# A change to a kernel

A Trainium2 kernel in Tile for eight cores. Each change is traced through the code before it is run; then its result is given, and at the end why.

## The inputs

From the reference program:

~~~python
D_MODEL = 2048
BATCH = 1
SEQ = 256
DEPTH = 1
D_MIX = D_MODEL
RET_HEADS = 8
RET_DK = 128
RET_DV = 128
RET_QK_WIDTH = RET_HEADS * RET_DK
RET_WIDTH = RET_HEADS * RET_DV
RET_CHUNK = 128
SWA_HEADS = 16
SWA_KV_HEADS = 2
SWA_HEAD_DIM = 64
SWA_WIDTH = SWA_HEADS * SWA_HEAD_DIM
SWA_KV_WIDTH = SWA_KV_HEADS * SWA_HEAD_DIM
WINDOW = 128
MEM_LEN = 256
XA_HEADS = 4
XA_HEAD_DIM = D_MODEL // XA_HEADS
D_FF = 5632
ROPE_THETA = 10000.0
EPS = 1e-6
IN_SIZES = [RET_QK_WIDTH, RET_QK_WIDTH, RET_WIDTH, RET_WIDTH, SWA_WIDTH, SWA_KV_WIDTH, SWA_KV_WIDTH]
IN_COLS = sum(IN_SIZES)
IN_SPLITS = [int(v) for v in np.cumsum(IN_SIZES)[:-1]]
kernel_name = "hymba_retention_swa_macaron_block"
_drawn_inputs = setup_float32
def setup_float32(seed: int = 0) -> dict:
    key = jax.random.key(0)
    ks = jax.random.split(key, 24)
    f32 = jnp.float32
    L, D = DEPTH, D_MODEL
    def w(k, shape, fan_in):
        return jax.random.normal(k, shape, f32) * (fan_in ** -0.5)
    def gain(k, shape):
        return 1.0 + 0.02 * jax.random.normal(k, shape, f32)
    return {
        "x": jax.random.normal(ks[0], (BATCH, SEQ, D), f32),
        "mem": jax.random.normal(ks[1], (BATCH, MEM_LEN, D), f32),
        "ffn1_norm": gain(ks[2], (L, D)),
        "ffn1_w_gate": w(ks[3], (L, D, D_FF), D),
        "ffn1_w_up": w(ks[4], (L, D, D_FF), D),
        "ffn1_w_down": w(ks[5], (L, D_FF, D), D_FF),
        "mix_norm": gain(ks[6], (L, D)),
        "w_in": w(ks[7], (L, D, IN_COLS), D),
        "ret_gn_gain": gain(ks[8], (L, RET_WIDTH)),
        "swa_sinks": 0.5 * jax.random.normal(ks[9], (L, SWA_HEADS), f32),
        "w_out": w(ks[10], (L, D_MIX, D), D_MIX),
        "xa_norm": gain(ks[11], (L, D)),
        "mem_norm": gain(ks[12], (L, D)),
        "xa_wq": w(ks[13], (L, D, D), D),
        "xa_wkv": w(ks[14], (L, D, 2 * D), D),
        "xa_wo": w(ks[15], (L, D, D), D),
        "ffn2_norm": gain(ks[16], (L, D)),
        "ffn2_w_gate": w(ks[17], (L, D, D_FF), D),
        "ffn2_w_up": w(ks[18], (L, D, D_FF), D),
        "ffn2_w_down": w(ks[19], (L, D_FF, D), D_FF),
        "final_norm": gain(ks[20], (D,)),
    }
def setup_float32(seed=0):
    import zlib
    import numpy as np
    out = dict(_drawn_inputs(seed))
    spreads = {}
    factors = {'ffn1_norm': 5.414,
     'mix_norm': 3.41,
     'ret_gn_gain': 7.801,
     'swa_sinks': 62.656,
     'xa_norm': 8.0,
     'mem_norm': 8.0,
     'ffn2_norm': 7.964,
     'final_norm': 8.242}
    for name, (base, spread) in spreads.items():
        noise = np.random.default_rng([zlib.crc32(name.encode()), seed]).standard_normal(out[name].shape)
        drawn = base * np.exp(spread * noise) if base else spread * noise
        out[name] = __import__('jax').numpy.asarray(drawn.astype(out[name].dtype))
    for name, factor in factors.items():
        out[name] = (out[name] * factor).astype(out[name].dtype)
    return out
def setup_inputs():
    return {k: jnp.asarray(v).astype(jnp.bfloat16) for k, v in setup_float32(0).items()}
~~~

## The kernel

This version passes the check below. Parts that the changes do not touch are left out, as marked.

~~~python
import numpy as np
import ml_dtypes
from concourse import mybir
import concourse.bass as bass
from concourse.expressions import smin
from concourse.replica_groups import get_cc_xor_peer_info
G8 = [list(range(8))]
G2 = [[0, 1], [2, 3], [4, 5], [6, 7]]
BF = mybir.dt.bfloat16
F16 = mybir.dt.float16
F32 = mybir.dt.float32
AF = mybir.ActivationFunctionType
ALU = mybir.AluOpType
AX = mybir.AxisListType
ET = mybir.EngineType
EPS = 1e-6
DUMP = None
def input_shard_spec():
    A = ("core_a", "core_b", "hbm")
    return {
        "ffn1_w_gate": (None, None, A),
        "ffn1_w_up": (None, None, A),
        "ffn1_w_down": (None, A, None),
        "ffn2_w_gate": (None, None, A),
# ... lines 25 to 36 left out
def make_tables():
    d = np.arange(128)
    pos = np.arange(256, dtype=np.float32)
    def rope_tab(dim):
        inv = (10000.0 ** (-np.arange(0, dim, 2, dtype=np.float32) / dim)).astype(np.float32)
        ang = pos[None, :] * inv[:, None]
        c, s = np.cos(ang), np.sin(ang)
        cc = np.concatenate([c, c], 0)
        ss = np.concatenate([-s, s], 0)
        return np.tile(cc, (128 // dim, 1)), np.tile(ss, (128 // dim, 1))
# ... lines 47 to 79 left out
def kernel(tc, ins, outs):
# ... lines 81 to 88 left out
    def dump(name, ap):
        if DUMP is not None:
            DUMP(name, ap)
    SYNC = mybir.DependencyInfo(mybir.DependencyClass.Sync, mybir.DependencyReason.DATA)
    clk = dict(pe=0.0, dma=0.0, last=None)
    def mm(o, lhsT, rhs, start=True, stop=True):
        clk["pe"] += o.free_size() * (0.00052 if lhsT.dtype != F32 else 0.0021)
        clk["last"] = nc.tensor.matmul(o, lhsT, rhs, start=start, stop=stop)
    def tr(o, src, eye):
        clk["pe"] += 0.066
        clk["last"] = nc.tensor.transpose(o, src, eye)
    def xdma(us, pre=0.8, post=1.4):
        clk["dma"] = max(clk["dma"], clk["pe"] + pre) + us
        return clk["dma"] + post
# ... lines 103 to 108 left out
    ):
        def ps(dt=F32, n=512, name="ps"):
            return pp.tile([128, n], dt, name=name, tag="ps")
        def at(shape, dt, name, tag=None, bufs=None):
            return ap.tile(list(shape), dt, name=name, tag=tag or name, bufs=bufs)
        def big(name, shape, dt):
            return at(shape, dt, name, "big8", 3)
        def s4(name, shape, dt):
            return at(shape, dt, name, "s4", 7)
        def hg4(name):
            return at((128, 16, 128), F16, name, "hg4", 4)
        def two(name, shape, dt):
            return at(shape, dt, name, "two", 2)
        def one(name, shape=(128, 256), dt=F32):
            return at(shape, dt, name, "one", 6)
        def half(name, shape=(128, 128), dt=F32):
            return at(shape, dt, name, "half", 12)
        def qtr(name, shape=(128, 128), dt=F16):
            return at(shape, dt, name, "qtr", 6)
        def col(name, n=2):
            return at((128, n), F32, name, "col", 32)
        xtok = big("xtok", [128, 2, 2048], BF)
        xv = ins["x"][0].rearrange("(t p) n -> p t n", p=128)
        eyeb = at([128, 128], BF, "eyeb")
# ... lines 133 to 145 left out
        CROW = (0, 128, 320, 448, 576, 256)
        GOFF = (0, 128, 768, 896, 1024)
        UOFF = (1152, 1280, 384, 512, 640)
        SEGS = (("gate", 0, 320, 0), ("up", 256, 448, 320), ("gate", 320, 384, 768), ("up", 0, 256, 1152))
        def gu_tile(n):
            return [wp.tile([128, 4, 1408], BF, name=f"{n}_w{q}", tag="wgu", bufs=4) for q in range(4)]
        def gu_load(W, n, k0, kn, seg):
            nm, lo, wd, dst = SEGS[seg]
            v = ins[f"{n}_w_{nm}"][0].rearrange("(k p) n -> p k n", p=128)
            kk = k0 % 4
            return nc.sync.dma_start(out=W[k0 // 4][:, kk : kk + kn, dst : dst + wd], in_=v[:, k0 : k0 + kn, lo : lo + wd])
        def w8(name, shape=(128, 16, 256)):
            return wp.tile(list(shape), BF, name=name, tag="w8", bufs=7)
# ... lines 159 to 175 left out
        def later(us, f):
            loads.append((us, f))
# ... lines 178 to 185 left out
        def ld_win(s, kc):
            if kc == 0:
                win[s] = w8(f"win{s}")
            return nc.sync.dma_start(out=win[s][:, 8 * kc : 8 * kc + 8], in_=wiv[:, 8 * kc : 8 * kc + 8, bass.ds(segoff[s], 256)])
# ... lines 190 to 201 left out
        def ld(key, f):
            def go():
                late[key], ins_ = f()
                return ins_
            return go
        def ld_mtok():
            t = big("mtok", [128, 2, 2048], BF)
            return t, nc.sync.dma_start(out=t[:], in_=ins["mem"][0].rearrange("(t p) n -> p t n", p=128))
        def ld_wkv(i):
            t = w8(f"wkv{i}")
            return t, nc.sync.dma_start(out=t[:], in_=ins["xa_wkv"][0].rearrange("(k p) n -> p k n", p=128)[:, :, bass.ds(pid * 256 + 2048 * i, 256)])
        def ld_wout():
            t = w8("wout")
            return t, nc.sync.dma_start(out=t[:], in_=ins["w_out"][0].rearrange("(k p) n -> p k n", p=128))
        def ld_wq():
            t = w8("wq", (128, 8, 512))
            return t, nc.sync.dma_start(out=t[:], in_=ins["xa_wq"][0].rearrange("(k p) n -> p k n", p=128))
        wov = ins["xa_wo"][0].rearrange("(k p) (s m c) -> p k s m c", p=128, s=8, m=2)
        def ld_wo(k):
            late[f"wo{k}"] = True
            if k == 0:
                late["wo"] = w8("wo", (128, 4, 1024))
            return nc.sync.dma_start(out=late["wo"][:, k].rearrange("p (s c) -> p s c", s=8), in_=wov[:, k, :, bass.ds(mm_, 1), :].rearrange("p s m c -> p s (m c)"))
        def ld_gu2(q, sg):
            late[f"gu{q}{sg}"] = True
            if q == 0 and sg == 0:
                late["f2W"] = gu_tile("f2")
            return gu_load(late["f2W"], "ffn2", 4 * q, 4, sg)
        def ld_dn2(c):
            late[f"dn{c}"] = True
            if c % 2 == 0:
                late[f"f2d{c // 2}"] = w8(f"f2d{c // 2}", (128, 2, 8, 256))
            t = late[f"f2d{c // 2}"]
            v = ins["ffn2_w_down"][0].rearrange("(r x) n -> x r n", x=704)
            if c < 5:
                return nc.sync.dma_start(out=t[:, c % 2], in_=v[CROW[c] : CROW[c] + 128])
            return nc.sync.dma_start(out=t[0:64, 1], in_=v[256:320])
        def gu2(qs, sgs=range(4)):
            for q in qs:
                for sg in sgs:
                    later(1.2, lambda q=q, sg=sg: ld_gu2(q, sg))
        later(3.2, ld("wk", lambda: ld_wkv(0)))
        gu2((0, 1))
        later(3.2, ld("wv", lambda: ld_wkv(1)))
        later(3.2, ld("wq", ld_wq))
        later(3.2, ld("wout", ld_wout))
        gu2((2,))
        for k in range(4):
            later(1.6, lambda k=k: ld_wo(k))
        gu2((3,))
        for c in range(6):
            later(1.6, lambda c=c: ld_dn2(c))
        def pump(force=None):
            while loads and clk["dma"] < clk["pe"] + 2.0:
                us, f = loads.pop(0)
                before = set(late)
                i = f()
                tc.add_manual_dep(i.ins, clk["last"].ins.name, SYNC, reason="pace")
                clk["dma"] = max(clk["dma"], clk["pe"]) + us
                for key in set(late) - before:
                    avail[key] = clk["dma"] + 2.2
        eye16, prot, pswa, cmat = (t16[:, 128 * i : 128 * i + 128] for i in range(4))
        cosr, sinr, coss, sins = (t16[:, 512 + 256 * i : 768 + 256 * i] for i in range(4))
        ones32 = at([128, 128], F32, "ones32")
        nc.vector.memset(ones32[:], 1.0)
        onesb = at([128, 128], BF, "onesb")
        nc.vector.memset(onesb[:], 1.0)
        mhalf = at([128, 2], F32, "mhalf")
        nc.vector.memset(mhalf[:], -0.5)
        eye32 = at([128, 128], F32, "eye32")
        nc.vector.tensor_copy(eye32[:], eyeb[:])
        gT = at([128, 25], F32, "gT")
        gX = at([128, 16], F32, "gX")
        g_own = {n: gT[:, 16 + 2 * i : 18 + 2 * i] for i, n in enumerate(("mix", "xa", "ffn2", "final"))}
        hgn = at([128, 1], F32, "hgn")
        sinkb = at([128, 2], F32, "sinkb")
        def rstd_col(ssum, name, n=1, scale=1.0 / 2048):
            ms = col(name + "_ms", n)
            nc.vector.tensor_scalar(ms[:], ssum, scale, EPS, ALU.mult, ALU.add)
            r = col(name, n)
            nc.gpsimd.tensor_tensor(r[:], ms[:], mhalf[:, 0:n], ALU.pow)
            return r
        def diag(c, name):
            dg = half(name + "_dg")
            nc.vector.tensor_scalar(dg[:], eye32[:], c, None, ALU.mult)
            return dg
        def spread(cols, name):
            pb = ps()
            for i, c in enumerate(cols):
                mm(pb[:, i * 128 : i * 128 + 128], ones32[:], diag(c, name)[:])
            return pb
        def rho_bc(rho, name):
            pb = spread([rho[:]], name)
            o = half(name + "_bc")
            nc.vector.tensor_copy(o[:], pb[:, 0:128])
            return o
        def tok_ssq(tok, t, name):
            ssq = col(name + "_ssq", 1)
            junk = s4("junk", [128, 2048], BF)
            nc.scalar.activation(junk[:], tok[:, t], AF.Square, accum_out=ssq[:])
            return ssq
        hgx, rx, h0 = [None, None], [None, None], [None, None]
        rhox, sx, isx = [None, None], [None, None], [None, None]
        def x_transposes(T):
            hx = hg4(f"hgx{T}")
            for q in range(2):
                pt = ps(BF, 1024)
                for k in range(8):
                    tr(pt[:, k * 128 : k * 128 + 128], xtok[:, T, (8 * q + k) * 128 : (8 * q + k) * 128 + 128], eyeb[:])
                if q == 0:
                    nc.vector.tensor_tensor(hx[:, 0:8, :], pt[:].rearrange("p (k t) -> p k t", k=8), gX[:, 0:8, None].to_broadcast([128, 8, 128]), ALU.mult)
                else:
                    for k in range(8, 16):
                        nc.scalar.activation(hx[:, k, :], pt[:, (k - 8) * 128 : (k - 7) * 128], AF.Copy, scale=gX[:, k : k + 1])
            hgx[T] = hx
        def x_stats(T):
            r = rstd_col(tok_ssq(xtok, T, "x")[:], f"rsx{T}")
            s = col("sxc", 1)
            nc.vector.tensor_scalar(s[:], r[:], 1.0, None, ALU.min)
            ri = col("rmsx", 1)
            nc.vector.reciprocal(ri[:], r[:])
            isx[T] = at([128, 1], F32, f"isx{T}")
            nc.vector.tensor_scalar(isx[T][:], ri[:], 1.0, None, ALU.max)
            rx[T] = (r, s)
            xo = half("xown", (128, 256), BF)
            nc.vector.tensor_copy(xo[:], xtok[:, T, bass.ds(pid * 256, 256)])
            h0[T] = xo
# ... lines 329 to 341 left out
        GROUPS = ((0, 1), (2, 3), (4, 5))
        def ffn_mm(pt, W, hg, gi, k):
            Wk = W[k // 4][:, k % 4]
            st, sp_ = k == 0, k == 15
            if gi < 2:
                a, b = GROUPS[gi]
                offs = (GOFF[a], GOFF[b], UOFF[a], UOFF[b])
            else:
                offs = (GOFF[4], UOFF[4], 256)
            for i, o in enumerate(offs):
                mm(pt[:, i * 128 : i * 128 + 128], Wk[:, o : o + 128], hg[:, k, :], start=(st and i == 0), stop=(sp_ and i == len(offs) - 1))
        def glu(pt, gi, rho):
            n = 2 if gi < 2 else 1
            def part(g, u, rg, ru, shape, dst):
                sl = slice(0, shape[0])
                gs = one("gs")
                us = half("us", (128, 256), F16)
                th = half("th", (128, 256), F16)
                w = half("w", (128, 256), F16)
                v = lambda t: t[sl, 0 : 128 * n].rearrange("p (a b) -> p a b", a=n)
                nc.vector.tensor_tensor(v(gs), g.rearrange("p (a b) -> p a b", a=n), rg, ALU.mult)
                nc.scalar.activation(th[sl, 0 : 128 * n], gs[sl, 0 : 128 * n], AF.Tanh, scale=0.5)
                nc.vector.tensor_tensor(v(us), u.rearrange("p (a b) -> p a b", a=n), ru, ALU.mult)
                nc.vector.scalar_tensor_tensor(w[sl, 0 : 128 * n], th[sl, 0 : 128 * n], 1.0, gs[sl, 0 : 128 * n], ALU.add, ALU.mult)
                nc.vector.tensor_tensor(dst, w[sl, 0 : 128 * n], us[sl, 0 : 128 * n], ALU.mult)
            hl = half(f"hid{gi}", (128, 256), F16)
            bc = lambda lo, hi, m: rho[lo:hi, None, :].to_broadcast([hi - lo, m, 128])
            if gi < 2:
                part(pt[:, 0:256], pt[:, 256:512], bc(0, 128, 2), bc(0, 128, 2), (128, 256), hl[:])
            else:
                part(pt[:, 0:128], pt[:, 128:256], bc(0, 128, 1), bc(0, 128, 1), (128, 128), hl[:, 0:128])
                part(pt[0:64, 256:384], pt[64:128, 256:384], bc(0, 64, 1), bc(64, 128, 1), (64, 128), hl[0:64, 128:256])
            return hl
        def residual(po, h, name, factor):
            hn = at([128, 2, 128], F32, name, "hs", 4)
            nc.vector.scalar_tensor_tensor(hn[:].rearrange("p b t -> p (b t)"), po, factor, h[:].rearrange("p b t -> p (b t)"), ALU.mult, ALU.add)
            return hn
        def gather(pairs, us, stream):
            with tc.collective(replica_groups=G8, shared_outs=[d for d, _ in pairs], sems=len(pairs), stream=stream) as cc:
                for i, (d, s_) in enumerate(pairs):
                    inc = cc.remote_dma_broadcast_einops(d, s_, remote_sem=cc.sems[i], repeat="R p f -> S p R f")
                    cc.wait_inc(cc.sems[i], inc, acquire=[d])
            return xdma(us)
        def alltoall(dst, src, us, stream):
            with tc.collective(replica_groups=G8, shared_outs=[dst], sems=1, stream=stream) as cc:
                inc = cc.remote_dma_broadcast_einops(dst, src, remote_sem=cc.sems[0], rearrange="R p S f -> S p R f")
                cc.wait_inc(cc.sems[0], inc, acquire=[dst])
            return xdma(us)
        def norm_send(h, gain, name, T):
            hg = hg4("hg_" + name)
            loc = half("hgloc", (128, 2, 128), F16)
            for b in range(2):
                nc.vector.scalar_tensor_tensor(loc[:, b], h[:, b], gain[:, b : b + 1], sx[T][:], ALU.mult, ALU.mult)
            at_ = gather([(hg[:].rearrange("p (r b) t -> p r (b t)", b=2), loc[:].rearrange("p b t -> p (b t)"))], 1.5, T)
            return hg, at_
        def square(h):
            sq = half("sq", (128, 2, 128), BF)
            nc.scalar.activation(sq[:], h[:], AF.Square)
            return sq
        def ssq_send(sq, T):
            pr_ = ps()
            for b in range(2):
                mm(pr_[0:1, 0:128], onesb[:, 0:1], sq[:, b], start=(b == 0), stop=(b == 1))
            row = half("ssrow", (1, 128))
            nc.vector.tensor_copy(row[:], pr_[0:1, 0:128])
            rows = half("ssr", (8, 128))
            with tc.collective(replica_groups=G8, shared_outs=[rows[:]], sems=1, stream=2 + T) as cc:
                inc2 = cc.remote_dma_broadcast_einops(rows[:], row[:], remote_sem=cc.sems[0], repeat="R p f -> S (R p) f")
                cc.wait_inc(cc.sems[0], inc2, acquire=[rows[:]])
            return rows
        def ssq_done(rows, name, T=None):
            pc = ps()
            mm(pc[:, 0:1], rows[:], ones32[0:8, 0:1])
            r = rstd_col(pc[:, 0:1], "rs_" + name)
            if T is None:
                return r
            rho = col("rho_" + name, 1)
            nc.vector.tensor_tensor(rho[:], r[:], isx[T][:], ALU.mult)
            return rho
        pg = ps(BF, 1024)
        tr(pg[:, 0:16], growx[:], eyeb[0:16, 0:16])
        nc.vector.tensor_copy(gX[:], pg[:, 0:16])
        x_transposes(0)
        fp = [[ps(name="fps") for _ in range(3)] for _ in range(2)]
        for k in range(4):
            for gi in range(3):
                ffn_mm(fp[0][gi], f1W, hgx[0], gi, k)
        x_transposes(1)
        pg = ps(BF, 1024)
        tr(pg[:, 0:25], grow[:], eyeb[0:25, 0:25])
        x_stats(0)
        x_stats(1)
        nc.vector.tensor_copy(gT[:], pg[:, 0:25])
        nc.vector.tensor_scalar(hgn[:], gT[:, 24:25], 0.5, None, ALU.mult)
        pk = ps()
        mm(pk[:, 0:2], onesb[0:1, :], sinkr[:])
        nc.vector.tensor_copy(sinkb[:], pk[:, 0:2])
        for k in range(4, 8):
# ... lines 440 to 444 left out
        for k in range(8, 16):
# ... lines 446 to 448 left out
            if k >= 14:
                x_spread(k - 14)
        clk["dma"] = clk["pe"] + 1.0
        shared = {}
        class Task:
            def __init__(self, gen, prio):
                self.gen, self.prio, self.ready, self.after = gen, prio, clk["pe"], ()
        done = set()
        def swa(T):
# ... lines 458 to 461 left out
            SQ, SKV = shared["SQ", T], shared["SKV", T]
# ... lines 463 to 521 left out
        def rope(direct, rotated, cosT, sinT, name):
            t1, t2 = one("t1"), one("t2")
            nc.vector.tensor_tensor(v2(t2[:]), v2(rotated), bc2(sinT), ALU.mult)
            nc.vector.tensor_tensor(v2(t1[:]), v2(direct), bc2(cosT), ALU.mult)
            dst = at([128, 2, 128], F16, name)
            nc.vector.tensor_tensor(dst[:].rearrange("p a b -> p (a b)"), t1[:], t2[:], ALU.add)
            return dst
        def ret(T):
# ... lines 530 to 532 left out
            QK, VG = shared["QK", T], shared["VG", T]
# ... lines 534 to 573 left out
        def exchange(T, raw0, raw12):
            sq_, skv_ = qtr("SQ"), half("SKV", (128, 2, 128), F16)
            qk_, vg_ = half("QK", (128, 2, 128), F16), half("VG", (128, 2, 128), F16)
            with tc.collective(replica_groups=G8, alternate_barrier_sems=True, stream=4 + T, shared_outs=[sq_[:], skv_[:], qk_[:], vg_[:]], sems=2) as cc:
                for arm in tc.SwitchCoreId([ET.Pool], n=128):
                    m = arm.logical % 2
                    for x in (1, 0):
                        to = get_cc_xor_peer_info(arm.logical, x)
                        b = m ^ x
                        def send(dst, src, sem):
                            cc.remote_dma(dst, src, remote_sem=sem, pid=to.peer_pid, routing_id=to.peer_routing_id, dma_engine_mask=to.peer_dma_mask)
                        if m == 0:
                            send(sq_[:], raw0[:, b], cc.sems[0])
                            send(qk_[:], raw12[:, b], cc.sems[1])
                        else:
                            send(skv_[:], raw0[:], cc.sems[0])
                            send(vg_[:], raw12[:, b], cc.sems[1])
                cc.wait_inc(cc.sems[0], 32, acquire=[sq_[:], skv_[:]])
                cc.wait_inc(cc.sems[1], 32, acquire=[qk_[:], vg_[:]])
            at_ = xdma(0.5, 1.0, 2.0)
            shared["SQ", T], shared["SKV", T], shared["QK", T], shared["VG", T] = sq_, skv_, qk_, vg_
        def chain(T):
# ... lines 596 to 601 left out
            hl = [glu(fp[T][gi], gi, rhox[T]) for gi in range(3)]
            yield 3.2 if T == 0 else 1.5
            xs = s4("dxs", [128, 16, 128], F16)
            xr = s4("dxr", [128, 8, 256], F16)
            for q in range(4):
                po = ps(name="po")
                for c in range(6):
                    np_ = 128 if c < 5 else 64
                    for j in range(4):
                        n = (4 * q + j) * 128
                        w = f1d[c // 2][0:np_, c % 2, n : n + 128]
                        mm(po[:, j * 128 : j * 128 + 128], w, hl[c // 2][0:np_, (c % 2) * 128 : (c % 2) * 128 + 128], start=(c == 0 and j == 0), stop=(c == 5 and j == 3))
                dst = xs[:, 4 * q : 4 * q + 4].rearrange("p a b -> p (a b)")
                if q % 2 == 0:
                    nc.vector.tensor_scalar(dst, po[:], 0.25, None, ALU.mult)
                else:
                    nc.scalar.activation(dst, po[:], AF.Copy, scale=0.25)
                if q < 3:
                    yield 0.0
            yield -alltoall(xr[:], xs[:].rearrange("p (s b) t -> p s (b t)", b=2), 1.5, T)
            po = ps(name="po")
            for r in range(8):
                mm(po[:, 0:256], eye16b, xr[:, r], start=(r == 0), stop=(r == 7))
            h1 = residual(po[:, 0:256], h0[T], "h1", 1.0)
            hg1, at_ = norm_send(h1, g_own["mix"], "n1", T)
            sq = square(h1)
            yield 1.3
            rows = ssq_send(sq, T)
            yield -max(at_, clk["pe"] + 2.5)
            pa, pbk = ps(), ps()
            raw0 = half("raw0", (128, 2, 128), F16)
            raw12 = one("raw12", (128, 2, 2, 128), F16)
            for b in range(2):
                for k in range(16):
                    mm(pa[:, b * 128 : b * 128 + 128], win[0][:, k, b * 128 : b * 128 + 128], hg1[:, k, :], start=(k == 0), stop=(k == 15))
            nc.scalar.activation(raw0[:].rearrange("p b t -> p (b t)"), pa[:, 0:256], AF.Copy)
            yield 0.0
            rho = ssq_done(rows, "n1", T)
            for s in range(2):
                for b in range(2):
                    i = 2 * b + s
                    for k in range(16):
                        mm(pbk[:, i * 128 : i * 128 + 128], win[1 + s][:, k, b * 128 : b * 128 + 128], hg1[:, k, :], start=(k == 0), stop=(k == 15))
                if s == 0:
                    yield 0.0
            nc.scalar.activation(raw12[:].rearrange("p b s t -> p (b s t)"), pbk[:], AF.Copy)
            exchange(T, raw0, raw12)
            at_ = xdma(0.0, 1.0, 2.0)
            rb = rho_bc(rho, "rho1")
            tabs = []
            for i, src in enumerate((coss, sins, cosr, sinr)):
                tb = at([128, 128], F32, f"rtab{i}")
                nc.vector.tensor_tensor(tb[:], src[:, T * 128 : T * 128 + 128], rb[:], ALU.mult)
                tabs.append(tb)
            shared["rho", T], shared["rb", T], shared["tabs", T] = rho, rb, tabs
            yield -at_
            yield [(swa(T), 2 * T), (ret(T), 2 * T)]
            yield "wout"
            wout = late["wout"]
            po = ps(name="po")
            for i, (m, s) in enumerate(((shared["mret", T], 0), (shared["mswa", T], 1))):
                for r in range(8):
                    for b in range(2):
                        mm(po[:, b * 128 : b * 128 + 128], wout[:, s * 8 + r, b * 128 : b * 128 + 128], m[:, r], start=(i == 0 and r == 0 and b == 0), stop=(i == 1 and r == 7 and b == 1))
            h2 = residual(po[:, 0:256], h1, "h2", 1.0)
            hg2, at_ = norm_send(h2, g_own["xa"], "n2", T)
            sq = square(h2)
            yield 1.3
            rows = ssq_send(sq, T)
            yield -max(at_, clk["pe"] + 2.5)
            yield "Bl"
            Af, Bl = shared["Af"], shared["Bl"]
            rho = ssq_done(rows, "n2", T)
            rhoc = col("rhoc", 1)
            nc.vector.tensor_scalar(rhoc[:], rho[:], 512.0 ** -0.5, None, ALU.mult)
            sc = ps()
            for k in range(16):
                mm(sc[:, 0:256], hg2[:, k], Af[:, k], start=(k == 0), stop=(k == 15))
            mx = col("xmx", 1)
            nc.vector.tensor_reduce(mx[:], sc[:, 0:256], AX.X, ALU.max)
            nmx = col("xnmx", 1)
            nc.vector.scalar_tensor_tensor(nmx[:], mx[:], -1.0, rhoc[:], ALU.mult, ALU.mult)
            pe = one("xpe")
            ls = col("xls", 1)
            nc.scalar.activation(pe[:], sc[:, 0:256], AF.Exp, bias=nmx[:], scale=rhoc[:], accum_out=ls[:])
            rl = col("xrl", 1)
            nc.vector.reciprocal(rl[:], ls[:])
            pn = half("xpn", (128, 256), F16)
            nc.vector.tensor_scalar(pn[:], pe[:], rl[:], None, ALU.mult)
            yield 2.3
            ptp = ps(F16, 1024)
            for mb in range(2):
                tr(ptp[:, mb * 128 : mb * 128 + 128], pn[:, mb * 128 : mb * 128 + 128], eye16)
            pT = half("xpT", (128, 2, 128), F16)
            nc.vector.tensor_copy(pT[:].rearrange("p a b -> p (a b)"), ptp[:, 0:256])
            yield 0.6
            xs = two("xs", [128, 8, 128], BF)
            xr = two("xr", [128, 8, 128], BF)
            for q in range(2):
                pt = ps()
                for j in range(4):
                    S = 4 * q + j
                    for mb in range(2):
                        mm(pt[:, j * 128 : j * 128 + 128], Bl[:, mb, S * 128 : S * 128 + 128], pT[:, mb], start=(mb == 0), stop=(mb == 1))
                dst = xs[:, 4 * q : 4 * q + 4].rearrange("p a b -> p (a b)")
                if q == 0:
                    nc.vector.tensor_copy(dst, pt[:])
                else:
                    nc.scalar.activation(dst, pt[:], AF.Copy)
            yield -alltoall(xr[:], xs[:], 0.8, T)
            po = ps(name="po")
            for b in range(2):
                for hh in range(4):
                    mm(po[:, b * 128 : b * 128 + 128], eyeb[:], xr[:, 2 * hh + b], start=(hh == 0), stop=(hh == 3))
            h3 = residual(po[:, 0:256], h2, "h3", 1.0)
            hg3, at_ = norm_send(h3, g_own["ffn2"], "n3", T)
            sq = square(h3)
            yield 1.3
            rows = ssq_send(sq, T)
            yield -max(at_, clk["pe"] + 2.5)
            yield "gu33"
            f2W = late["f2W"]
            hida = []
            for gi in range(3):
                pt = ps(name="fps")
                for k in range(16):
                    ffn_mm(pt, f2W, hg3, gi, k)
                    if k == 7:
                        if gi == 0:
                            rho = ssq_done(rows, "n3", T)
                        yield 0.0
                if gi == 0:
                    rb = rho_bc(rho, "rho3")
                hl = glu(pt, gi, rb)
                hd = s4(f"hida{gi}", [128, 8, 256], F16)
                if gi < 2:
                    gather([(hd[:], hl[:])], 1.5, T if gi == 0 else 2 + T)
                else:
                    at_ = gather([(hd[:, :, 0:128], hl[:, 0:128]), (hd[0:64, :, 128:256], hl[0:64, 128:256])], 1.1, T) + 2.0
                hida.append(hd)
                if gi < 2:
                    yield 0.0
            yield -at_
            yield "dn5"
            po = ps(name="po")
            for c in range(6):
                for r in range(8):
                    for b in range(2):
                        np_ = 128 if c < 5 else 64
                        wsrc = late[f"f2d{c // 2}"][0:np_, c % 2, r, b * 128 : b * 128 + 128]
                        rhs = hida[c // 2][0:np_, r, (c % 2) * 128 : (c % 2) * 128 + 128]
                        mm(po[:, b * 128 : b * 128 + 128], wsrc, rhs, start=(c == 0 and r == 0 and b == 0), stop=(c == 5 and r == 7 and b == 1))
                if c < 5:
                    yield 0.0
            h4 = residual(po[:, 0:256], h3, "h4", 0.25)
            yall = s4(f"yall{T}", [128, 8, 256], BF)
            sq = square(h4)
            hgf = one("hgf", (128, 2, 128))
            for b in range(2):
                nc.vector.tensor_scalar(hgf[:, b], h4[:, b], g_own["final"][:, b : b + 1], None, ALU.mult)
            nc.vector.memset(yall[:], 0.0)
            yield 0.8
            rows = ssq_send(sq, T)
            yt = ps()
            for b in range(2):
                tr(yt[:, b * 128 : b * 128 + 128], hgf[:, b], eye32[:])
            yield 2.0
            rsf = ssq_done(rows, "n4")
            yl = half("yl", (128, 256), BF)
            nc.vector.tensor_scalar(yl[:], yt[:, 0:256], rsf[:], None, ALU.mult)
            with tc.collective(replica_groups=G8, alternate_barrier_sems=True, stream=4 + T, shared_outs=[yall[:]], sems=1) as cc:
                for arm in tc.SwitchCoreId([ET.Pool], n=128):
                    r = arm.logical % 8
                    to = get_cc_xor_peer_info(arm.logical, r)
                    cc.remote_dma(yall[:, r], yl[:], remote_sem=cc.sems[0], pid=to.peer_pid, routing_id=to.peer_routing_id, dma_engine_mask=to.peer_dma_mask)
                    if r == 0:
                        total = sum(bin(get_cc_xor_peer_info(arm.logical + q, q).peer_dma_mask).count("1") for q in range(8))
                        cc.wait_inc(cc.sems[0], total, acquire=[yall[:]])
            nc.sync.dma_start(out=out[0, T * 128 : T * 128 + 128, :], in_=yall[:].rearrange("p r c -> p (r c)"))
            yield 0.0
        def memory():
            mtok = late["mtok"]
            hgm = big("hgm", [128, 16, 256], F16)
            rsm = []
            for t in range(2):
                parts = col("m_parts", 4)
                for q in range(4):
                    junk = one("mjunk", (128, 512), BF)
                    nc.scalar.activation(junk[:], mtok[:, t, 512 * q : 512 * q + 512], AF.Square, accum_out=parts[:, q : q + 1])
                    yield 0.7
                ssq = col("m_ssq", 1)
                nc.vector.tensor_reduce(ssq[:], parts[:], AX.X, ALU.add)
                rsm.append(rstd_col(ssq[:], f"rsm{t}"))
            yield 1.0
            pbm = spread([r[:] for r in rsm], "m")
            rsmb = one("rsmb")
            nc.vector.tensor_copy(rsmb[:], pbm[:, 0:256])
            for q in range(8):
                pt = ps(BF, 1024)
                for k in range(2):
                    for t in range(2):
                        tr(pt[:, (2 * k + t) * 128 : (2 * k + t) * 128 + 128], mtok[:, t, (2 * q + k) * 128 : (2 * q + k) * 128 + 128], eyeb[:])
                for k in range(2):
                    nc.vector.scalar_tensor_tensor(hgm[:, 2 * q + k, :], pt[:, 256 * k : 256 * k + 256], gT[:, 2 * q + k : 2 * q + k + 1], rsmb[:], ALU.mult, ALU.mult)
                yield 0.5
            kvl = two("kvl", [128, 2, 2, 256], F16)
            kvf = s4("kvf", [128, 2, 4, 256], F16)
            for i, key in enumerate(("wk", "wv")):
                yield key
                pt = ps()
                for b in range(2):
                    for k8 in range(0, 16, 8):
                        for k in range(k8, k8 + 8):
                            mm(pt[:, b * 256 : b * 256 + 256], late[key][:, k, b * 128 : b * 128 + 128], hgm[:, k, :], start=(k == 0), stop=(k == 15))
                        yield 0.0
                nc.scalar.activation(kvl[:, i].rearrange("p b t -> p (b t)"), pt[:], AF.Copy)
            kv_at = pair_exchange(kvf, [kvl[:, 0], kvl[:, 1]], lambda m, i: kvf[:, i, 2 * m : 2 * m + 2])
            yield "wq"
            wqT = big("wqT", [128, 4, 1024], BF)
            for e in range(4):
                pt = ps(BF, 1024)
                for k in range(8):
                    tr(pt[:, k * 128 : k * 128 + 128], late["wq"][:, k, e * 128 : e * 128 + 128], eyeb[:])
                nc.vector.tensor_copy(wqT[:, e, 0:512], pt[:, 0:512])
                nc.scalar.activation(wqT[:, e, 512:1024], pt[:, 512:1024], AF.Copy)
                yield 0.3
            yield -kv_at
            Al = s4("Al", [128, 8, 256], F16)
            Af = big("Af", [128, 16, 256], F16)
            for k2 in range(4):
                pt = ps()
                for kk in range(2):
                    k = 2 * k2 + kk
                    for e in range(4):
                        mm(pt[:, kk * 256 : kk * 256 + 256], wqT[:, e, k * 128 : k * 128 + 128], kvf[:, 0, e], start=(e == 0), stop=(e == 3))
                nc.scalar.activation(Al[:, 2 * k2 : 2 * k2 + 2].rearrange("p a b -> p (a b)"), pt[:], AF.Copy)
                yield 0.0
            af_at = pair_exchange(Af, [Al[:]], lambda m, i: Af[:, 8 * m : 8 * m + 8])
            yield "wo3"
            Bl = s4("Bl", [128, 2, 1024], F16)
            for mb in range(2):
                for nb in range(2):
# ... lines 844 to 850 left out
        def pair_exchange(dst, locs, slot):
            with tc.collective(replica_groups=G8, alternate_barrier_sems=True, stream=6, shared_outs=[dst[:]], sems=1) as cc:
                for arm in tc.SwitchCoreId([ET.Pool], n=128):
                    m = arm.logical % 2
                    for x in (1, 0):
                        to = get_cc_xor_peer_info(arm.logical, x)
                        for i, l in enumerate(locs):
                            cc.remote_dma(slot(m, i), l, remote_sem=cc.sems[0], pid=to.peer_pid, routing_id=to.peer_routing_id, dma_engine_mask=to.peer_dma_mask)
                cc.wait_inc(cc.sems[0], 32 * len(locs), acquire=[dst[:]])
            return xdma(1.5, 1.0, 2.0)
        eye16b = eyeb[:]
        class Task:
            def __init__(self, gen, prio, parent=None, need=None):
                self.gen, self.prio, self.parent, self.need = gen, prio, parent, need
                self.name = gen.__name__
                self.ready, self.kids = clk["pe"], 0
        def has_mtok():
            return clk["pe"] >= avail.get("mtok", 1e9)
# ... lines 869 to 900 left out
~~~

## The check

Each version is built for the chip and then run in the instruction-level simulator with its race detector on. The run must end, and the outputs must be finite and agree with the reference within bounds. A version can fail by a data race, a semaphore race, a deadlock, NaN or inf, wrong values, a read of memory that it has not written, or a refusal by the build. The simulator fills memory that was never written with NaN and refuses most reads of bytes that still belong to an earlier tile. Tile gives a tile its slot at its first write; tiles of one tag take their slots in the order in which the code first writes them, while other ready work may be reordered; a deadlock over slots is found when the kernel is built. The race detector takes semaphore waits and drains, with what follows from them, as order. Queue order serves between TensorE's matmuls and transposes, except in the row-tile case below; on another engine it does not order a compute instruction's write after an earlier compute instruction's read, whatever the distance. It also counts as data races, when nothing orders them, two engines on one PSUM bank and 32-partition quadrant, reads included; two matmuls from different row tiles of one tiling mode into one bank and quadrant; and two Pool instructions in which different Q7 cores both read or both write the same 16 partitions, the cores being counted from each operand's start partition. A wait on an engine's compute instruction covers its earlier compute instructions. Most reads of SBUF or PSUM bytes last written under another tensor's name are refused, padding included.

## Change 1, to the kernel above

~~~diff
--- before.py
+++ after.py
@@ -9,6 +9,7 @@
 BF = mybir.dt.bfloat16
 F16 = mybir.dt.float16
 F32 = mybir.dt.float32
+U16 = mybir.dt.uint16
 AF = mybir.ActivationFunctionType
 ALU = mybir.AluOpType
 AX = mybir.AxisListType
@@ -245,10 +246,9 @@
         later(3.2, ld("wv", lambda: ld_wkv(1)))
         later(3.2, ld("wq", ld_wq))
         later(3.2, ld("wout", ld_wout))
-        gu2((2,))
         for k in range(4):
             later(1.6, lambda k=k: ld_wo(k))
-        gu2((3,))
+        gu2((2, 3))
         for c in range(6):
             later(1.6, lambda c=c: ld_dn2(c))
         def pump(force=None):
@@ -387,34 +387,34 @@
                 inc = cc.remote_dma_broadcast_einops(dst, src, remote_sem=cc.sems[0], rearrange="R p S f -> S p R f")
                 cc.wait_inc(cc.sems[0], inc, acquire=[dst])
             return xdma(us)
-        def norm_send(h, gain, name, T):
-            hg = hg4("hg_" + name)
+        def norm_loc(h, gain, T):
             loc = half("hgloc", (128, 2, 128), F16)
             for b in range(2):
                 nc.vector.scalar_tensor_tensor(loc[:, b], h[:, b], gain[:, b : b + 1], sx[T][:], ALU.mult, ALU.mult)
-            at_ = gather([(hg[:].rearrange("p (r b) t -> p r (b t)", b=2), loc[:].rearrange("p b t -> p (b t)"))], 1.5, T)
-            return hg, at_
-        def square(h):
-            sq = half("sq", (128, 2, 128), BF)
-            nc.scalar.activation(sq[:], h[:], AF.Square)
-            return sq
-        def ssq_send(sq, T):
+            return loc, square(h)
+        def norm_send(loc, sq, name, T):
+            hg = hg4("hg_" + name)
             pr_ = ps()
             for b in range(2):
                 mm(pr_[0:1, 0:128], onesb[:, 0:1], sq[:, b], start=(b == 0), stop=(b == 1))
             row = half("ssrow", (1, 128))
             nc.vector.tensor_copy(row[:], pr_[0:1, 0:128])
             rows = half("ssr", (8, 128))
-            with tc.collective(replica_groups=G8, shared_outs=[rows[:]], sems=1, stream=2 + T) as cc:
-                inc2 = cc.remote_dma_broadcast_einops(rows[:], row[:], remote_sem=cc.sems[0], repeat="R p f -> S (R p) f")
-                cc.wait_inc(cc.sems[0], inc2, acquire=[rows[:]])
-            return rows
-        def ssq_done(rows, name, T=None):
+            with tc.collective(replica_groups=G8, shared_outs=[hg[:], rows[:]], sems=2, stream=T) as cc:
+                d = hg[:].rearrange("p (r b) t -> p r (b t)", b=2)
+                inc = cc.remote_dma_broadcast_einops(d, loc[:].rearrange("p b t -> p (b t)"), remote_sem=cc.sems[0], repeat="R p f -> S p R f")
+                inc2 = cc.remote_dma_broadcast_einops(rows[:], row[:], remote_sem=cc.sems[1], repeat="R p f -> S (R p) f")
+                cc.wait_inc(cc.sems[0], inc, acquire=[hg[:]])
+                cc.wait_inc(cc.sems[1], inc2, acquire=[rows[:]])
+            return hg, rows, xdma(1.5, 0.3, 1.4)
+        def square(h):
+            sq = half("sq", (128, 2, 128), BF)
+            nc.scalar.activation(sq[:], h[:], AF.Square)
+            return sq
+        def ssq_done(rows, name, T):
             pc = ps()
             mm(pc[:, 0:1], rows[:], ones32[0:8, 0:1])
             r = rstd_col(pc[:, 0:1], "rs_" + name)
-            if T is None:
-                return r
             rho = col("rho_" + name, 1)
             nc.vector.tensor_tensor(rho[:], r[:], isx[T][:], ALU.mult)
             return rho
@@ -623,11 +623,10 @@
             for r in range(8):
                 mm(po[:, 0:256], eye16b, xr[:, r], start=(r == 0), stop=(r == 7))
             h1 = residual(po[:, 0:256], h0[T], "h1", 1.0)
-            hg1, at_ = norm_send(h1, g_own["mix"], "n1", T)
-            sq = square(h1)
+            loc, sq = norm_loc(h1, g_own["mix"], T)
             yield 1.3
-            rows = ssq_send(sq, T)
-            yield -max(at_, clk["pe"] + 2.5)
+            hg1, rows, at_ = norm_send(loc, sq, "n1", T)
+            yield -at_
             pa, pbk = ps(), ps()
             raw0 = half("raw0", (128, 2, 128), F16)
             raw12 = one("raw12", (128, 2, 2, 128), F16)
@@ -664,19 +663,19 @@
                     for b in range(2):
                         mm(po[:, b * 128 : b * 128 + 128], wout[:, s * 8 + r, b * 128 : b * 128 + 128], m[:, r], start=(i == 0 and r == 0 and b == 0), stop=(i == 1 and r == 7 and b == 1))
             h2 = residual(po[:, 0:256], h1, "h2", 1.0)
-            hg2, at_ = norm_send(h2, g_own["xa"], "n2", T)
-            sq = square(h2)
+            loc, sq = norm_loc(h2, g_own["xa"], T)
             yield 1.3
-            rows = ssq_send(sq, T)
-            yield -max(at_, clk["pe"] + 2.5)
+            hg2, rows, at_ = norm_send(loc, sq, "n2", T)
+            yield -at_
             yield "Bl"
             Af, Bl = shared["Af"], shared["Bl"]
-            rho = ssq_done(rows, "n2", T)
-            rhoc = col("rhoc", 1)
-            nc.vector.tensor_scalar(rhoc[:], rho[:], 512.0 ** -0.5, None, ALU.mult)
             sc = ps()
             for k in range(16):
                 mm(sc[:, 0:256], hg2[:, k], Af[:, k], start=(k == 0), stop=(k == 15))
+                if k == 11:
+                    rho = ssq_done(rows, "n2", T)
+                    rhoc = col("rhoc", 1)
+                    nc.vector.tensor_scalar(rhoc[:], rho[:], 512.0 ** -0.5, None, ALU.mult)
             mx = col("xmx", 1)
             nc.vector.tensor_reduce(mx[:], sc[:, 0:256], AX.X, ALU.max)
             nmx = col("xnmx", 1)
@@ -714,11 +713,10 @@
                 for hh in range(4):
                     mm(po[:, b * 128 : b * 128 + 128], eyeb[:], xr[:, 2 * hh + b], start=(hh == 0), stop=(hh == 3))
             h3 = residual(po[:, 0:256], h2, "h3", 1.0)
-            hg3, at_ = norm_send(h3, g_own["ffn2"], "n3", T)
-            sq = square(h3)
+            loc, sq = norm_loc(h3, g_own["ffn2"], T)
             yield 1.3
-            rows = ssq_send(sq, T)
-            yield -max(at_, clk["pe"] + 2.5)
+            hg3, rows, at_ = norm_send(loc, sq, "n3", T)
+            yield -at_
             yield "gu33"
             f2W = late["f2W"]
             hida = []
@@ -754,21 +752,19 @@
                 if c < 5:
                     yield 0.0
             h4 = residual(po[:, 0:256], h3, "h4", 0.25)
-            yall = s4(f"yall{T}", [128, 8, 256], BF)
-            sq = square(h4)
-            hgf = one("hgf", (128, 2, 128))
+            yall = big(f"yall{T}", [128, 8, 258], U16)
+            nc.gpsimd.memset(yall[:], 0)
+            loc, sq = norm_loc(h4, g_own["final"], T)
+            yield 0.8
+            yt = ps(F16, 1024)
             for b in range(2):
-                nc.vector.tensor_scalar(hgf[:, b], h4[:, b], g_own["final"][:, b : b + 1], None, ALU.mult)
-            nc.vector.memset(yall[:], 0.0)
-            yield 0.8
-            rows = ssq_send(sq, T)
-            yt = ps()
+                tr(yt[:, b * 128 : b * 128 + 128], loc[:, b], eye16)
+            yl = one("yl", (128, 258), U16)
+            nc.vector.tensor_copy(yl[:, 0:256].bitcast(F16), yt[:, 0:256])
+            pc = ps()
             for b in range(2):
-                tr(yt[:, b * 128 : b * 128 + 128], hgf[:, b], eye32[:])
-            yield 2.0
-            rsf = ssq_done(rows, "n4")
-            yl = half("yl", (128, 256), BF)
-            nc.vector.tensor_scalar(yl[:], yt[:, 0:256], rsf[:], None, ALU.mult)
+                mm(pc[:, 0:1], sq[:, b], onesb[:, 0:1], start=(b == 0), stop=(b == 1))
+            nc.vector.tensor_copy(yl[:, 256:258].bitcast(F32), pc[:, 0:1])
             with tc.collective(replica_groups=G8, alternate_barrier_sems=True, stream=4 + T, shared_outs=[yall[:]], sems=1) as cc:
                 for arm in tc.SwitchCoreId([ET.Pool], n=128):
                     r = arm.logical % 8
@@ -777,33 +773,50 @@
                     if r == 0:
                         total = sum(bin(get_cc_xor_peer_info(arm.logical + q, q).peer_dma_mask).count("1") for q in range(8))
                         cc.wait_inc(cc.sems[0], total, acquire=[yall[:]])
-            nc.sync.dma_start(out=out[0, T * 128 : T * 128 + 128, :], in_=yall[:].rearrange("p r c -> p (r c)"))
+            ssf = col("ssf", 1)
+            nc.vector.tensor_reduce(ssf[:], yall[:, :, 256:258].bitcast(F32).rearrange("p r o -> p (r o)"), AX.X, ALU.add)
+            rsf = rstd_col(ssf[:], "rs_n4")
+            rho = col("rho_n4", 1)
+            nc.vector.tensor_tensor(rho[:], rsf[:], isx[T][:], ALU.mult)
+            yo = s4(f"yo{T}", [128, 8, 256], BF)
+            for i, eng in enumerate((nc.sync, nc.scalar)):
+                nc.vector.tensor_scalar(yo[:, 4 * i : 4 * i + 4], yall[:, 4 * i : 4 * i + 4, 0:256].bitcast(F16), rho[:], None, ALU.mult)
+                eng.dma_start(out=out[0, T * 128 : T * 128 + 128, 1024 * i : 1024 * i + 1024], in_=yo[:, 4 * i : 4 * i + 4].rearrange("p r c -> p (r c)"))
             yield 0.0
         def memory():
             mtok = late["mtok"]
             hgm = big("hgm", [128, 16, 256], F16)
-            rsm = []
+            parts = [col(f"m_parts{t}", 4) for t in range(2)]
+            for q in range(4):
+                sl = slice(512 * q, 512 * q + 512)
+                ja = one("mjunka", (128, 512), BF)
+                nc.scalar.activation(ja[:], mtok[:, 0, sl], AF.Square, accum_out=parts[0][:, q : q + 1])
+                jv = one("mjunkv", (128, 512), BF)
+                nc.vector.scalar_tensor_tensor(jv[:], mtok[:, 1, sl], 1.0, mtok[:, 1, sl], ALU.mult, ALU.mult, accum_out=parts[1][:, q : q + 1])
+                if q % 2 == 1:
+                    yield 1.2
+            dg = []
             for t in range(2):
-                parts = col("m_parts", 4)
-                for q in range(4):
-                    junk = one("mjunk", (128, 512), BF)
-                    nc.scalar.activation(junk[:], mtok[:, t, 512 * q : 512 * q + 512], AF.Square, accum_out=parts[:, q : q + 1])
-                    yield 0.7
                 ssq = col("m_ssq", 1)
-                nc.vector.tensor_reduce(ssq[:], parts[:], AX.X, ALU.add)
-                rsm.append(rstd_col(ssq[:], f"rsm{t}"))
-            yield 1.0
-            pbm = spread([r[:] for r in rsm], "m")
-            rsmb = one("rsmb")
-            nc.vector.tensor_copy(rsmb[:], pbm[:, 0:256])
+                nc.vector.tensor_reduce(ssq[:], parts[t][:], AX.X, ALU.add)
+                r = rstd_col(ssq[:], f"rsm{t}")
+                d = half(f"m_dg{t}", (128, 128), F16)
+                nc.vector.tensor_scalar(d[:], eye32[:], r[:], None, ALU.mult)
+                dg.append(d)
+            yield 2.0
             for q in range(8):
-                pt = ps(BF, 1024)
+                pt = ps()
                 for k in range(2):
                     for t in range(2):
-                        tr(pt[:, (2 * k + t) * 128 : (2 * k + t) * 128 + 128], mtok[:, t, (2 * q + k) * 128 : (2 * q + k) * 128 + 128], eyeb[:])
-                for k in range(2):
-                    nc.vector.scalar_tensor_tensor(hgm[:, 2 * q + k, :], pt[:, 256 * k : 256 * k + 256], gT[:, 2 * q + k : 2 * q + k + 1], rsmb[:], ALU.mult, ALU.mult)
-                yield 0.5
+                        o = (2 * k + t) * 128
+                        mm(pt[:, o : o + 128], mtok[:, t, (2 * q + k) * 128 : (2 * q + k) * 128 + 128], dg[t][:], start=(k + t == 0), stop=(k + t == 2))
+                if q % 2 == 0:
+                    nc.vector.tensor_tensor(hgm[:, 2 * q : 2 * q + 2, :], pt[:].rearrange("p (k t) -> p k t", k=2), gT[:, 2 * q : 2 * q + 2, None].to_broadcast([128, 2, 256]), ALU.mult)
+                else:
+                    for k in range(2):
+                        nc.scalar.activation(hgm[:, 2 * q + k, :], pt[:, 256 * k : 256 * k + 256], AF.Copy, scale=gT[:, 2 * q + k : 2 * q + k + 1])
+                if q % 2 == 1:
+                    yield 0.6
             kvl = two("kvl", [128, 2, 2, 256], F16)
             kvf = s4("kvf", [128, 2, 4, 256], F16)
             for i, key in enumerate(("wk", "wv")):
~~~

### Trace

1. The hunks in order.
- A `U16` alias is added.
- In the load list, the `wo` loads move ahead of `gu2` quarter 2 (tags `w8`, `wgu`).
- `norm_send` is split into `norm_loc` (`hgloc`, `sq`, tag `half`) and a send with one collective on stream T, two semaphores, and outputs `hg` and `rows`. `ssq_done` loses its `T is None` branch.
- The n1, n2 and n3 call sites change. At n2 `ssq_done` moves inside the score loop at k == 11.
- In the tail, `yall` becomes `big` [128, 8, 258] U16 and `yl` becomes `one` [128, 258] U16 carrying F16 data plus one F32. `yo` is new in `s4`, and there are two output DMAs.
- `memory` gets squares split between ScalarE and VectorE, F16 diagonals, and matmuls in place of the transposes.

2. Loads. Can moving `wo` ahead of the last two `gu2` quarters make a cycle? The printed `w8` order stays wk, wv, wq, wout, wo, f2d0 to f2d2, so slots rotate as before. The `wgu` tag has four slots, first held by f1W. `gu_tile` is still called at q == 0, and for their slots quarters 2 and 3 only await the first FFN's matmuls. `Bl` awaits "wo3" and FFN2 awaits "gu33"; nothing that frees a slot for `wo` needs the later gu loads. No cycle appears.

3. `norm_send`. Do the two broadcasts mix their semaphores? `hg` uses `cc.sems[0]` with `inc`, and `rows` uses `cc.sems[1]` with `inc2`; each wait names its own semaphore and acquires its own tile. Both outputs are in `shared_outs`. `row` is copied from `pr_[0:1, 0:128]` before the send, and `loc` is written in full for b = 0 and 1. `square` is defined below `norm_loc`, but both definitions run before any chain calls them. Distinct semaphores close this one.

4. Waits that left with the removed lines. The old ssq collective on stream 2+T carried only the `rows` wait, which is now inside the new collective. FFN2's gathers on T and 2+T keep their own.

5. n2. At k = 0 `sc` starts, and at k = 11 `pc = ps()` takes another tile and so another bank. The start of `pc` clears only its own bank. k = 12 to 15 then continue in `sc`, and k = 15 stops. `rhoc` is first read by `nmx`, after the loop. Does the interleaved group lose bits? Two live PSUM tiles are in different banks, so no.

6. Tail values. Is the scaling still right without the raw h4? `loc` = h4·gain·sx, with s = min(r, 1). `rho` = rsf·isx, with isx = max(1/r, 1) = 1/s, so sx and isx cancel per token. The filling of `sx` lies in `x_spread`, left out, but n1 to n3 already use the pair in this way. `pc[:, 0:1]` = sum over b of sq[:, b].T @ ones gives one value per token on token partitions, with start at b = 0 and stop at b = 1. The eight owners' values are added by `tensor_reduce`, then scaled by 1/2048. It equals the old sum of `rows`.

7. Tail layout. A `yall` row is 516 bytes; the F32 sits at 516r + 512, which is 512 for r = 0, 2576 for r = 4 and 4124 for r = 7, all multiples of 4. The last ends at 4128, the tile size. U16 to F16 keeps the element size. `yl` is filled by two VectorE writes, 0:256 and 256:258, so all 258 elements are written before the send. The transposes write F16 into an F16 PSUM tile with unit step and even runs; the Trainium skill's PSUM page says each element then lands at its own address. VectorE reads PSUM at any dtype.

8. Cores other than r = 0 have no wait: do they read unwritten bytes or produce inf? `nc.gpsimd.memset(yall[:], 0)` covers all 8×258 elements in SBUF, legal for Pool. Where no data arrives, ssf = 0, rsf = (1e-6)^-0.5 = 1000, and yo = 0·rho = 0, finite. At r == 0 the wait for `total` acquires `yall` before the VectorE reduce, and the collective names it in `shared_outs`, so its start follows the memset.

9. Slots for `yall` and `yo`. The `big` order is xtok, mtok, hgm, wqT, Af, yall0, yall1 over three slots. xtok ends in `x_stats`, mtok after the eight q trips, hgm after wk and wv, wqT after Al, and Af after the second T's scores. yall0 comes when at most Af is live, and yall1 with yall0, so there is room. `yo` is written after that T's hida reads; six hida tiles at most plus Bl fill seven `s4` slots, and this T's three are released in code before `yo`.

10. `half` gains two diagonals living through eight trips, against short ones before. Could twelve be exceeded? Six hid and two diagonals make eight once both GLUs are done. Overlap with a GLU's us, th and w would come near the limit, but that needs `memory` past its squares and two yields while a GLU is still unwritten. The task order is left out, so this remains a possibility without evidence. `one` takes mjunka and mjunkv, each dead at once.

11. `memory` matmuls. For q = 0, columns 0, 128, 256 and 384 of one bank are written; start is true only at k = t = 0 and stop only at k = t = 1. Do the later groups add to stale data? The Trainium skill's PSUM page says the first flag clears the bits of the whole bank on the written quadrants, so the other three column ranges overwrite. Trips 3 and 7 do the same with a fresh tile. The product mtok_block.T @ diag(r) gives feature × token scaled by r, which matches the former transpose times rsmb. Even q multiply by gT[:, 2q:2q+2] broadcast on VectorE with one PSUM input; odd q use ScalarE scale. All sixteen `hgm` blocks are written (q = 7: 14 and 15).

12. The statistics. `parts[0]` and `parts[1]` get four columns each before the reduce. The VectorE form writes BF junk with an F32 accumulator; squares with scalar 1.0 are right if that output sums, as ScalarE's does. The Trainium skill does not say what this accumulator computes for this op. The r values in F16 add about 2^-11, well within BF input error.

13. Output. `nc.sync` and `nc.scalar` each store 1024 disjoint columns from a half of `yo` written just before by VectorE; Tile waits on each write.

14. No printed line leads to a failure. The riskiest new access is the VectorE read of `yall` with its packed F32; the full Pool memset and `cc.wait_inc(cc.sems[0], total, acquire=[yall[:]])` close it. What remains is the accumulator semantics and the `half` count under the hidden task order. The forecast is a pass.

Verdict before the run: it passes the check (chance of passing: 77 in 100).

### Result

The version passed the check.

## Why change 1 passed

A near version produced NaN or inf:

~~~text
concourse.bass_interp.WorkerFailure: Worker process crashed during simulation: 3 (exit code 1), 4 (exit code 1), 5 (exit code 1), 6 (exit code 1), 7 (exit code 1), 8 (exit code 1)
Worker 3 raised bass_rust.NonfiniteError: yl_4250 has 2 nan elements, 0.006056201550387597%
(The other workers' errors are in this exception's `raised`, and on stderr.)
~~~

From that version to this one:

~~~diff
--- before.py
+++ after.py
@@ -10,4 +10,5 @@
 F16 = mybir.dt.float16
 F32 = mybir.dt.float32
+U16 = mybir.dt.uint16
 AF = mybir.ActivationFunctionType
 ALU = mybir.AluOpType
@@ -752,6 +753,6 @@
                     yield 0.0
             h4 = residual(po[:, 0:256], h3, "h4", 0.25)
-            yall = big(f"yall{T}", [128, 8, 258], F16)
-            nc.gpsimd.memset(yall[:], 0.0)
+            yall = big(f"yall{T}", [128, 8, 258], U16)
+            nc.gpsimd.memset(yall[:], 0)
             loc, sq = norm_loc(h4, g_own["final"], T)
             yield 0.8
@@ -759,6 +760,6 @@
             for b in range(2):
                 tr(yt[:, b * 128 : b * 128 + 128], loc[:, b], eye16)
-            yl = one("yl", (128, 258), F16)
-            nc.vector.tensor_copy(yl[:, 0:256], yt[:, 0:256])
+            yl = one("yl", (128, 258), U16)
+            nc.vector.tensor_copy(yl[:, 0:256].bitcast(F16), yt[:, 0:256])
             pc = ps()
             for b in range(2):
@@ -780,5 +781,5 @@
             yo = s4(f"yo{T}", [128, 8, 256], BF)
             for i, eng in enumerate((nc.sync, nc.scalar)):
-                nc.vector.tensor_scalar(yo[:, 4 * i : 4 * i + 4], yall[:, 4 * i : 4 * i + 4, 0:256], rho[:], None, ALU.mult)
+                nc.vector.tensor_scalar(yo[:, 4 * i : 4 * i + 4], yall[:, 4 * i : 4 * i + 4, 0:256].bitcast(F16), rho[:], None, ALU.mult)
                 eng.dma_start(out=out[0, T * 128 : T * 128 + 128, 1024 * i : 1024 * i + 1024], in_=yo[:, 4 * i : 4 * i + 4].rearrange("p r c -> p (r c)"))
             yield 0.0
~~~

The easiest place to break is the packed tail of `yl`. `nc.vector.tensor_copy(yl[:, 256:258].bitcast(F32), pc[:, 0:1])` stores the four bytes of a float32 in two 16-bit elements. What keeps it right is `yl = one("yl", (128, 258), U16)`: the send reads `yl[:]` with no bitcast, so as integers, which have no NaN pattern, and any float32 bits may lie in it. `yall` is U16 too, like the send's source, though its packed columns are read only through `.bitcast(F32)`, so this test does not need it.

The near version declared both as F16. Its message says `yl_4250 has 2 nan elements, 0.006056201550387597%`, and 128·258 = 33024 elements, of which 2 are 0.006056%. It names the tile `yl`. Its 256 data columns are filled from the same values in the version that passed, whose outputs are finite, so the two elements lie in the packed columns 256:258 and are low halves of the sums. A low half with five set exponent bits and a nonzero mantissa is a NaN as F16. A high half would need a float32 exponent of at least 248, which a sum of squares does not reach.

The deciding rule fits the message, which counts in 16-bit elements, and the repair: where an operand read is checked for finiteness, it is judged in the dtype of the view it is read through, and the send reads `yl[:]` with no bitcast, so in its declared dtype. The two `.bitcast(F16)` views then keep the data columns from being converted as integers. On a chip the near version would likely be harmless, since the arithmetic reads only 0:256 as F16; not run.

The trace in hindsight. The forecast was right. Steps 6 to 8 decided it, through scaling, layout and the memset, but none tested which dtype the packed float32 is checked in. Step 7 says only "U16 to F16 keeps the element size", and step 14 sets the risk in the `yall` read, closed by memset and wait.

Step 8 is false in "Cores other than r = 0 have no wait": a reader after the join waits for the largest arm count, and the join pads the other cores up to it. Its zeros, 1000 and finite result stand, since every core sends to the core with r = 0.

The result settles the accumulator doubt of step 12 and the `half` count of step 10 for this build. Step 10 rested on left-out task order, step 6 on left-out `x_spread`.

To carry over. When a change packs float32 bits into a 16-bit tile, check the dtype of each view that reads them: through a float16 view the halves can read as NaN to the simulator, through a uint16 view they cannot.
